# Transformer block with bidirectional gated recurrence, convolution branch, and squared-ReLU MLP

A Trainium2 kernel in Tile, and a series of changes to it. Each change is traced through the code, then its result is given.

The kernel streams weights from HBM through `raw` tiles, splits all but the `gemv` weights into an F32R high part and low part, and forms most large products from three TensorE matmuls that accumulate in PSUM banks. The foreground walks the projections in a fixed order: modulation, values, queries, forget gates, convolution and output gates, the mixing products, and four up and down passes of the MLP. Background generators carry the recurrence heads, the convolution, the readouts and the gain rows; `pump` advances up to three of them between foreground chunks by a credit in microseconds, and `finish` drives one to its end before the foreground needs it. Most activations live in 29 `page` slots, with smaller tags for head state and temporaries. Semaphores and slot waits are generated from the traced accesses, and `issue_after` places the VectorE work of a generator behind a recent weight split.

## The inputs

The reference program's inputs, by name, type and shape:

~~~text
x: float32 [1, 256, 2048]
c: float32 [1, 2048]
ctx: float32 [1, 256, 2048]
c_ctx: float32 [2048]
w_mod: float32 [1, 2048, 12288]
b_mod: float32 [1, 12288]
norm_pre_mix: float32 [1, 2048]
norm_post_mix: float32 [1, 2048]
norm_pre_mlp: float32 [1, 2048]
norm_post_mlp: float32 [1, 2048]
w_in: float32 [1, 2048, 11264]
conv_dw_w: float32 [1, 31, 1024]
conv_dw_b: float32 [1, 1024]
conv_ln_g: float32 [1, 1024]
conv_ln_b: float32 [1, 1024]
conv_pw_w: float32 [1, 1024, 2048]
hgrn_lb_logits: float32 [2, 2, 1024]
hgrn_norm_g: float32 [1, 1024]
hgrn_out_w: float32 [1, 1024, 2048]
w_out: float32 [1, 2048, 2048]
mlp_w1: float32 [1, 2048, 8192]
mlp_w2: float32 [1, 8192, 2048]
~~~

## The kernel

This version passes the check below.

~~~python
import collections
from contextlib import ExitStack
import numpy as np
import concourse.bass as bass
import concourse.tile as tile
from concourse import mybir
F32 = mybir.dt.float32
F32R = mybir.dt.float32r
I32 = mybir.dt.int32
U8 = mybir.dt.uint8
AF = mybir.ActivationFunctionType
ALU = mybir.AluOpType
P = 128
T = 256
D = 2048
KT = D // P
DH = 1024
NH = 8
CW = 31
PAD = 15
GW = 64
ROWS = T // GW
EPS = 1e-6
TW = 1024
PAGE = 1032
NPAGE = 29
AHEAD = 3
PB = 4
LIVE = 3
_PACK = [("c", 16), ("cc", 16), ("bmod", 96), ("g_pm", 16), ("g_qm", 16), ("g_pl", 16), ("g_ql", 16),
         ("dww", 8 * CW), ("dwb", 8), ("lng", 8), ("lnb", 8), ("lbl", 32), ("hng", 8), ("ident", 128), ("sel", 2)]
_OFF = {}
_o = 0
for _n, _w in _PACK:
    _OFF[_n] = (_o, _w)
    _o += _w
NPACK = _o
LEVELS = (1, 2, 4, 8, 16, 32, 64)
class Stream:
    def __init__(self, kn):
        self.kn = kn
        self.items = []
        self.done = 0
        self.ready = collections.deque()
    def add(self, ap, paged=False):
        self.items.append((ap, None, paged))
    def add_gemv(self, ap, fn):
        self.items.append((ap, fn, False))
    def prepare(self):
        ap, fn, paged = self.items[self.done]
        self.done += 1
        kn = self.kn
        nc = kn.nc
        raw = kn.wp.tile([P, TW], F32, name="raw", tag="raw", bufs=5)
        nc.sync.dma_start(raw, ap)
        if fn is not None:
            fn(raw)
            return
        if paged:
            hi, lo = (kn.page(F32R, "wpage")[:, :TW] for i in range(2))
        else:
            hi = kn.wp.tile([P, TW], F32R, name="whi", tag="whi", bufs=AHEAD)
            lo = kn.wp.tile([P, TW], F32R, name="wlo", tag="wlo", bufs=AHEAD)
        nc.scalar.activation(out=hi, in_=raw, func=AF.Copy)
        kn.los.append(nc.vector.tensor_tensor(lo, raw, hi.bitcast(F32), op=ALU.subtract))
        self.ready.append((hi, lo))
    def next(self):
        while len(self.ready) < AHEAD and self.done < len(self.items):
            self.prepare()
        while self.done < len(self.items) and self.items[self.done][1] is not None:
            self.prepare()
        return self.ready.popleft()
class Kernel:
    def __init__(self, ctx, tc, a, out):
        self.tc = tc
        self.nc = tc.nc
        self.a = a
        self.out = out
        self.wp = ctx.enter_context(tc.tile_pool(name="wp", bufs=1))
        self.pg = ctx.enter_context(tc.tile_pool(name="pg", bufs=1))
        self.sp = ctx.enter_context(tc.tile_pool(name="sp", bufs=1))
        self.cp = ctx.enter_context(tc.tile_pool(name="cp", bufs=1))
        self.ps = ctx.enter_context(tc.tile_pool(name="ps", bufs=1, space=bass.MemoryType.PSUM))
        self.bg = collections.deque()
        self.los = []
        self.credit = 0.0
    def push(self, gen):
        self.bg.append(gen)
        return gen
    def pump(self, us):
        self.credit = max(self.credit, min(self.credit + us, 3.0))
        for gen in list(self.bg)[:LIVE]:
            while self.credit > 0:
                try:
                    with self.tc.issue_after(self.los[-2].ins):
                        cost = next(gen)
                except StopIteration:
                    self.bg.remove(gen)
                    break
                if cost is None:
                    break
                self.credit -= cost
    def finish(self, gen):
        while gen in self.bg:
            self.credit = 100.0
            self.pump(0.0)
        self.credit = 0.0
    def page(self, dt, name):
        return self.pg.tile([P, PAGE], dt, name=name, tag="page", bufs=NPAGE)
    def bank(self):
        return self.ps.tile([P, 512], F32, name="bank", tag="bank", bufs=8)
    def small(self, n, name):
        if n <= T:
            return self.sp.tile([P, T], F32, name=name, tag="t1", bufs=8)[:, :n]
        if n <= 512:
            return self.sp.tile([P, 512], F32, name=name, tag="t2", bufs=8)[:, :n]
        return self.page(F32, name)[:, :n]
    def at(self, pages, b, n=1):
        return pages[b // PB][:, (b % PB) * T:(b % PB + n) * T]
    def pages(self, n, dt, name):
        return [self.page(dt, f"{name}{j}") for j in range(n)]
    def split(self, src, hi, lo):
        self.nc.scalar.activation(out=hi, in_=src, func=AF.Copy)
        self.nc.vector.tensor_tensor(lo, src, hi.bitcast(F32), op=ALU.subtract)
    def mm3(self, out, w, x, first, last):
        nc = self.nc
        nc.tensor.matmul(out, w[0], x[0], start=first, stop=False)
        nc.tensor.matmul(out, w[0], x[1], start=False, stop=False)
        nc.tensor.matmul(out, w[1], x[0], start=False, stop=last)
    def mm3r(self, out, x, w, first, last):
        nc = self.nc
        nc.tensor.matmul(out, x[0], w[0], start=first, stop=False)
        nc.tensor.matmul(out, x[0], w[1], start=False, stop=False)
        nc.tensor.matmul(out, x[1], w[0], start=False, stop=last)
    def blocks(self, n, x, nk, evac, us, group=2, first=0):
        for b0 in range(first, first + n, group):
            acc = self.bank()
            for j in range(group):
                o = acc[:, j * T:(j + 1) * T]
                for h in range(nk // 8):
                    hi, lo = self.stream.next()
                    for k8 in range(8):
                        k = 8 * h + k8
                        s = slice(k8 * P, (k8 + 1) * P)
                        self.mm3(o, (hi[:, s], lo[:, s]), x(k), k == 0, k == nk - 1)
                    if h < nk // 8 - 1 or j < group - 1:
                        self.pump(us)
            evac(b0, acc)
            self.pump(us)
    def rows(self, x, nk, evac, us):
        accs = [self.bank() for _ in range(4)]
        for k in range(nk):
            hi, lo = self.stream.next()
            for b in range(8):
                s = slice(b * P, (b + 1) * P)
                self.mm3(accs[b // 2][:, (b % 2) * T:(b % 2 + 1) * T], (hi[:, s], lo[:, s]), x(k), k == 0 and b % 2 == 0, k == nk - 1 and b % 2 == 1)
            if k < nk - 1:
                self.pump(us)
        for j in range(4):
            evac(2 * j, accs[j])
        self.pump(us)
    def tokens(self, x, evac, us):
        nc = self.nc
        for g in range(2):
            accs = [self.bank() for _ in range(4)]
            for k in range(KT):
                hi, lo = self.stream.next()
                xh, xl = x(k)
                for tb in range(2):
                    ts_ = slice(tb * P, (tb + 1) * P)
                    for j in range(2):
                        self.mm3r(accs[2 * tb + j], (xh[:, ts_], xl[:, ts_]), (hi[:, j * 512:(j + 1) * 512], lo[:, j * 512:(j + 1) * 512]), k == 0, k == KT - 1)
                if k < KT - 1:
                    self.pump(us)
            for tb in range(2):
                for j in range(2):
                    evac(tb, 2 * g + j, accs[2 * tb + j])
            self.pump(us)
    def cut(self, pages, tb, c):
        return pages[2 * tb + c // 2][:, (c % 2) * 512:(c % 2 + 1) * 512]
    def squares(self, out, src):
        junk = self.small(512, "junk")
        self.nc.scalar.activation(out=junk, in_=src, func=AF.Square, accum_out=out)
    def rstd_tok(self, parts):
        r = self.cp.tile([P, 2], F32, name="rtok", tag="rtok", bufs=4)
        self.nc.vector.tensor_reduce(r, parts.rearrange("p (t n) -> p t n", t=2), axis=mybir.AxisListType.X, op=ALU.add)
        self.rstd(r, r, 1.0 / D)
        return r
    def spread(self, cols, pages):
        nc = self.nc
        for j in range(4):
            ps = self.bank()
            for i in range(4):
                dg = self.small(P, "diag")
                nc.vector.tensor_scalar(out=dg, in0=self.v["ident"], scalar1=cols[:, 4 * j + i:4 * j + i + 1], scalar2=None, op0=ALU.mult)
                nc.tensor.matmul(ps[:, i * P:(i + 1) * P], self.ones, dg, start=True, stop=True)
            nc.scalar.copy(out=pages[j // 2][:, (j % 2) * 512:(j % 2 + 1) * 512], in_=ps)
            yield 1.4
    def rstd(self, ms, out, scale):
        nc = self.nc
        nc.scalar.activation(out=out, in_=ms, func=AF.Sqrt, scale=scale, bias=self.eps)
        nc.vector.reciprocal(out=out, in_=out)
    def run(self):
        nc, a = self.nc, self.a
        pack = self.cp.tile([P, NPACK], F32, name="pack")
        nc.sync.dma_start(pack, a["pack"])
        self.v = {n: pack[:, o:o + w] for n, (o, w) in _OFF.items()}
        v = self.v
        self.ones = self.cp.tile([P, P], F32, name="ones")
        nc.vector.memset(self.ones, 1.0)
        self.mean = self.cp.tile([P, P], F32, name="mean")
        nc.vector.memset(self.mean, 1.0 / DH)
        self.eps = self.cp.tile([P, 1], F32, name="eps")
        nc.vector.memset(self.eps, EPS)
        self.vp = []
        self.modv = self.cp.tile([P, 6 * KT], F32, name="modv")
        cc = pack[:, 0:32]
        sc = self.cp.tile([P, 32], F32, name="silu_c")
        nc.scalar.activation(out=sc, in_=cc, func=AF.Sigmoid)
        nc.vector.tensor_tensor(sc, sc, cc, op=ALU.mult)
        self.sc = sc
        s4 = self.cp.tile([P, KT * 4], F32R, name="s4")
        s4v = s4.rearrange("p (k f) -> p f k", f=4)
        for i in range(2):
            self.split(sc[:, i * 16:(i + 1) * 16], s4v[:, 2 * i, :], s4v[:, 2 * i + 1, :])
        lbl = v["lbl"].rearrange("p (d l h) -> p d l h", d=2, l=2)
        self.lb = self.cp.tile([P, 16], F32, name="lb")
        self.lbm = self.cp.tile([P, 16], F32, name="lbm")
        mx = self.cp.tile([P, 16], F32, name="lb_mx")
        e2 = self.cp.tile([P, 32], F32, name="lb_e")
        e2v = e2.rearrange("p (l d h) -> p l d h", l=2, d=2)
        mxv = mx.rearrange("p (d h) -> p d h", d=2)
        nc.vector.tensor_tensor(mxv, lbl[:, :, 0, :], lbl[:, :, 1, :], op=ALU.max)
        for l in range(2):
            nc.vector.tensor_tensor(e2v[:, l], lbl[:, :, l, :], mxv, op=ALU.subtract)
        nc.scalar.activation(out=e2, in_=e2, func=AF.Exp)
        nc.vector.tensor_tensor(mx, e2[:, 0:16], e2[:, 16:32], op=ALU.add)
        nc.vector.reciprocal(out=mx, in_=mx)
        nc.vector.tensor_tensor(self.lb, e2[:, 0:16], mx, op=ALU.mult)
        nc.vector.tensor_scalar(out=self.lbm, in0=self.lb, scalar1=-1.0, scalar2=1.0, op0=ALU.mult, op1=ALU.add)
        st = self.stream = Stream(self)
        steps = []
        n = 0
        for c in range(4):
            for which in (1, 0):
                for kq in range(8):
                    steps.append((c, which, kq))
                    st.add(a["wm0"][(4 * which + c) * 8 + kq])
                    if kq % 4 == 3 and (c, which, kq) >= (1, 0, 0) and (c, -which, kq) >= (1, -1, 7):
                        steps.append(None)
                        if n % 2 == 0:
                            st.add(a["wi0"][n // 2], paged=True)
                        n += 1
        for j in range((n + 1) // 2, 8):
            st.add(a["wi0"][j])
        gem = [(i, k, h) for i in range(4) for h in range(2) for k in range(KT)]
        gq = collections.deque(gem)
        def gemv(n):
            for _ in range(n):
                if gq:
                    i, k, h = gq.popleft()
                    st.add_gemv(a["wm1"][(i * KT + k) * 2 + h], lambda raw, i=i, k=k, h=h: self.gemv(raw, i, k, h))
        def w_in(b):
            for h in range(2):
                st.add(a["wi1"][2 * b + h])
        for j in range(8, 16):
            st.add(a["wi0"][j])
            gemv(1)
        for b in range(16, 24):
            w_in(b)
            gemv(1)
        for h in range(8):
            w_in(h)
            gemv(2)
            w_in(8 + h)
            gemv(2)
        for b in [*range(40, 48), *range(32, 40), *range(24, 32), *range(48, 80)]:
            w_in(b)
            if b % 7 < 2:
                gemv(1)
        for nm in ("who", "wpw"):
            for b in range(16):
                st.add(a[nm][b])
                if b % 2 == 0:
                    gemv(1)
        for b in range(32):
            st.add(a["wo"][b])
            if b % 2 == 0 and len(gq) > 2 * KT:
                gemv(1)
        assert len(gq) == 2 * KT
        def w1(q):
            for b in range(32):
                st.add(a["w1"][q * 32 + b])
                if b % 6 == 5:
                    gemv(1)
        def w2(q):
            for b in range(32):
                st.add(a["w2"][q * 32 + b])
                if b % 6 == 5:
                    gemv(1)
        for q in range(4):
            w1(q)
            w2(q)
        assert not gq
        bc = lambda r, n: r.rearrange("p (o t) -> p o t", o=1).broadcast_to([P, n, T])
        xt = [self.pages(4, F32, "x") for i in range(2)]
        hh, hl = ([self.pages(4, F32R, "h") for i in range(2)] for j in range(2))
        r4 = self.cp.tile([P, 4], F32, name="r4")
        def norms():
            ssq = self.cp.tile([P, 8], F32, name="ssq0")
            junk = self.page(F32, "junk")[:, :TW]
            for n in range(9):
                if n < 8:
                    i, tb, h = n // 4, n // 2 % 2, n % 2
                    nc.sync.dma_start(xt[i][2 * tb + h][:, :TW], a[("x", "ctx")[i]][tb * P:(tb + 1) * P, h * TW:(h + 1) * TW])
                if n:
                    nc.scalar.activation(out=junk, in_=xt[(n - 1) // 4][(n - 1) % 4][:, :TW], func=AF.Square, accum_out=ssq[:, n - 1:n])
                yield
            nc.vector.tensor_reduce(r4, ssq.rearrange("p (t n) -> p t n", n=2), axis=mybir.AxisListType.X, op=ALU.add)
            self.rstd(r4, r4, 1.0 / D)
            yield
        def hx(i):
            return lambda k: (self.at(hh[i], k), self.at(hl[i], k))
        A = self.cp.tile([P, 2 * KT], F32, name="A")
        Av = A.rearrange("p (i k) -> p i k", i=2)
        B = self.cp.tile([P, 2 * KT], F32, name="B")
        Bv = B.rearrange("p (i k) -> p i k", i=2)
        values = self.values(0, hx)
        turn = self.turn(xt, r4, [Av[:, 0], Av[:, 1]], [Bv[:, 0], Bv[:, 1]], hh, hl)
        def modulate(ch, which, ps):
            row = self.small(512, "row")[0:4, :]
            nc.scalar.copy(out=row, in_=ps[0:4, :])
            yield
            pt = self.bank()
            for j in range(4):
                nc.tensor.matmul(pt[:, 2 * j:2 * j + 2], row[:, j * P:(j + 1) * P], v["sel"][0:4, :], start=True, stop=True)
            dst = Av if which else Bv
            ks = slice(4 * ch, 4 * ch + 4)
            bm = v["bmod"][:, which * KT + 4 * ch:which * KT + 4 * ch + 4]
            for i in range(2):
                nc.vector.tensor_tensor(dst[:, i, ks], pt[:, 0:8].rearrange("p (j i) -> p i j", i=2)[:, i], bm, op=ALU.add)
                if which:
                    nc.vector.scalar_tensor_tensor(dst[:, i, ks], dst[:, i, ks], 1.0, v["g_pm"][:, ks], op0=ALU.add, op1=ALU.mult)
            if not which:
                yield
                next(turn)
                yield
                next(turn)
        late = iter(())
        normed = norms()
        for step in steps:
            if step is None:
                next(values)
                continue
            ch, which, kq = step
            if kq == 0:
                ps = self.bank()
            if ch == 0:
                next(normed, None)
            if kq in (1, 3, 5):
                next(late, None)
            hi, lo = st.next()
            for k2 in range(2):
                k = 2 * kq + k2
                s = slice(k2 * 512, (k2 + 1) * 512)
                w = s4[:, 4 * k:4 * k + 4]
                nc.tensor.matmul(ps[0:4, :], w, hi[:, s], start=(k == 0), stop=False)
                nc.tensor.matmul(ps[0:4, :], w, lo[:, s], start=False, stop=(k == KT - 1))
            if kq == 7:
                late = modulate(ch, which, ps)
                next(late)
        next(values)
        for _ in late:
            pass
        masks = self.cp.tile([P, 7 * P], U8, name="masks")
        mi = self.page(I32, "masks_in")[:, :7 * P]
        nc.gpsimd.dma_start(mi, a["masks"])
        nc.vector.tensor_copy(masks, mi)
        self.masks = masks.rearrange("p (l t) -> p l t", l=7)
        hlat = hx(0)
        for _ in values:
            pass
        for _ in self.values(1, hx):
            pass
        self.qp = self.pages(2, F32, "q")
        def ev_q(b, acc):
            sg = self.small(512, "sg")
            nc.scalar.activation(out=sg, in_=acc, func=AF.Sigmoid)
            nc.vector.scalar_tensor_tensor(self.at(self.qp, b, 2), acc, P ** -0.5, sg, op0=ALU.mult, op1=ALU.mult)
        self.blocks(8, hlat, KT, ev_q, 1.2)
        self.on = []
        self.osq = self.cp.tile([P, 2 * NH], F32, name="osq")
        self.ended = 0
        heads = []
        for h in range(NH):
            aL, aC = self.bank(), self.bank()
            for d in range(2):
                for hf in range(2):
                    hi, lo = st.next()
                    for i, o in ((1, aC), (0, aL)):
                        for k8 in range(8):
                            k = 8 * hf + k8
                            s = slice(k8 * P, (k8 + 1) * P)
                            self.mm3(o[:, d * T:(d + 1) * T], (hi[:, s], lo[:, s]), hx(i)(k), k == 0, k == KT - 1)
                        if (d, hf, i) != (1, 1, 0):
                            self.pump(1.95)
            e = self.page(F32, "fg")
            nc.scalar.activation(out=e[:, T:3 * T], in_=aL, func=AF.Sigmoid)
            nc.scalar.activation(out=e[:, :TW].rearrange("p (i t) -> p i t", t=T)[:, 0::3, :], in_=aC.rearrange("p (d t) -> p d t", d=2), func=AF.Sigmoid)
            heads.append(self.push(self.head(h, e, self.vp[h // 4])))
            if h > 2:
                self.finish(heads[h - 3])
            self.pump(1.95)
        cgp = self.pages(2, F32, "cg")
        def ev_cg(b, acc):
            nc.scalar.activation(out=self.at(cgp, b, 2), in_=acc, func=AF.Sigmoid)
        self.blocks(8, hlat, KT, ev_cg, 1.1)
        uh = self.pages(2, F32, "uh")
        uv = self.page(F32, "uv")
        RW = GW + 2 * PAD
        uhv = []
        for u in uh:
            nc.gpsimd.memset(u[:, :2 * ROWS * RW], 0.0)
            uhv += [u[:, j * ROWS * RW:(j + 1) * ROWS * RW].rearrange("p (r w) -> p r w", r=ROWS) for j in range(2)]
        uvv = uv[:, :4 * T].rearrange("p (b t) -> p b t", b=4)
        def ev_cv(b, acc):
            sg = self.at(cgp, b, 2)
            if b < 4:
                for j in range(2):
                    nc.vector.tensor_tensor(uhv[b + j][:, :, PAD:PAD + GW], acc[:, j * T:(j + 1) * T].rearrange("p (r w) -> p r w", r=ROWS),
                                            sg[:, j * T:(j + 1) * T].rearrange("p (r w) -> p r w", r=ROWS), op=ALU.mult)
            else:
                nc.vector.tensor_tensor(uvv[:, b - 4:b - 2, :], acc.rearrange("p (b t) -> p b t", b=2), sg.rearrange("p (b t) -> p b t", b=2), op=ALU.mult)
        self.blocks(8, hlat, KT, ev_cv, 1.1)
        conv = self.push(self.conv(uhv, uvv))
        self.sg = self.pages(2, F32, "silu_g")
        def ev_g(b, acc):
            sg = self.small(512, "sg")
            nc.scalar.activation(out=sg, in_=acc, func=AF.Sigmoid)
            for j in range(2):
                s = slice(j * T, (j + 1) * T)
                nc.vector.scalar_tensor_tensor(self.at(self.sg, b + j), acc[:, s], v["hng"][:, b + j:b + j + 1], sg[:, s], op0=ALU.mult, op1=ALU.mult)
        self.blocks(8, hlat, KT, ev_g, 1.1)
        for j in range(2):
            heads.append(self.push(self.readout(j)))
        gp = [[], []]
        def ev_gate(i):
            def ev(b, acc):
                if b % PB == 0:
                    gp[i].append(self.page(F32, "gate"))
                nc.scalar.activation(out=self.at(gp[i], b, 2), in_=acc, func=AF.Sigmoid)
            return ev
        self.blocks(16, hlat, KT, ev_gate(0), 1.1)
        self.blocks(16, hlat, KT, ev_gate(1), 1.1)
        for g in heads:
            self.finish(g)
        def ev_ho(b, acc):
            y = self.at(gp[1], b, 2)
            nc.vector.tensor_tensor(y, acc, y, op=ALU.mult)
        rx = lambda k: (self.at(self.rh, k), self.at(self.rl, k))
        self.blocks(16, rx, 8, ev_ho, 1.2)
        self.finish(conv)
        zh, zl = self.pages(4, F32R, "zh"), self.pages(4, F32R, "zl")
        def ev_pw(b, acc):
            z, y = self.at(gp[0], b, 2), self.at(gp[1], b, 2)
            nc.vector.tensor_tensor(z, acc, z, op=ALU.mult)
            nc.vector.tensor_tensor(z, z, y, op=ALU.add)
            self.split(z, self.at(zh, b, 2), self.at(zl, b, 2))
        cx = lambda k: (self.at(self.ch, k), self.at(self.cl, k))
        self.blocks(16, cx, 8, ev_pw, 1.2)
        xr = self.pages(4, F32, "xr")
        for j in range(4):
            nc.gpsimd.dma_start(xr[j][:, :TW], a["x"][(j // 2) * P:(j // 2 + 1) * P, (j % 2) * TW:(j % 2 + 1) * TW])
        yp = self.pages(4, F32, "y")
        mv = self.modv.rearrange("p (i k) -> p i k", k=KT)
        gain = self.cp.tile([P, KT], F32, name="gain")
        grow = self.pages(2, F32, "gain_row")
        ssq = self.cp.tile([P, 8], F32, name="ssq")
        def add_spread(i, g):
            nc.vector.tensor_tensor(gain, mv[:, i], v[g], op=ALU.mult)
            return self.push(self.spread(gain, grow))
        spread = add_spread(2, "g_qm")
        def ev_wo(tb, c, acc):
            self.finish(spread)
            self.squares(ssq[:, 4 * tb + c:4 * tb + c + 1], acc)
            nc.vector.tensor_tensor(self.cut(yp, tb, c), acc, grow[c // 2][:, (c % 2) * 512:(c % 2 + 1) * 512], op=ALU.mult)
        zx = lambda k: (self.at(zh, k), self.at(zl, k))
        self.tokens(zx, ev_wo, 1.4)
        A2 = self.cp.tile([P, KT], F32, name="A2")
        nc.vector.scalar_tensor_tensor(A2, mv[:, 4], 1.0, v["g_pl"], op0=ALU.add, op1=ALU.mult)
        r = self.rstd_tok(ssq)
        ssq2 = self.cp.tile([P, 8], F32, name="ssq2")
        for tb in range(2):
            for c in range(4):
                x1 = self.cut(xr, tb, c)
                nc.vector.scalar_tensor_tensor(x1, self.cut(yp, tb, c), r[:, tb:tb + 1], x1, op0=ALU.mult, op1=ALU.add)
                self.squares(ssq2[:, 4 * tb + c:4 * tb + c + 1], x1)
        r = self.rstd_tok(ssq2)
        h2h, h2l = self.pages(4, F32R, "h2h"), self.pages(4, F32R, "h2l")
        turn = self.turn([xr], r, [A2], [mv[:, 3]], [h2h], [h2l])
        next(turn)
        next(turn)
        def h2_first(k):
            if k % 2 == 0:
                next(turn, None)
            return h2x(k)
        h2x = lambda k: (self.at(h2h, k), self.at(h2l, k))
        y2 = self.pages(4, F32, "y2")
        hid = {}
        def up(q):
            uh_, ul_ = [], []
            hid[q] = (uh_, ul_)
            def ev(b, acc):
                if b % PB == 0:
                    uh_.append(self.page(F32R, "hidh"))
                    ul_.append(self.page(F32R, "hidl"))
                r = self.small(512, "relu")
                nc.scalar.activation(out=r, in_=acc, func=AF.Relu)
                sq = self.small(512, "rsq")
                nc.scalar.activation(out=sq, in_=r, func=AF.Square)
                self.split(sq, self.at(uh_, b, 2), self.at(ul_, b, 2))
            self.rows(h2x if q else h2_first, KT, ev, 1.4)
            self.blocks(8, h2x, KT, ev, 1.4, first=8)
        def down(q):
            uh_, ul_ = hid[q]
            def ev(tb, c, acc):
                y = self.cut(y2, tb, c)
                if q == 0:
                    nc.scalar.copy(out=y, in_=acc)
                elif q < 3:
                    nc.vector.tensor_tensor(y, acc, y, op=ALU.add)
                else:
                    self.finish(spread)
                    s = self.small(512, "ysum")
                    nc.vector.tensor_tensor(s, acc, y, op=ALU.add)
                    self.squares(ssq[:, 4 * tb + c:4 * tb + c + 1], s)
                    nc.vector.tensor_tensor(y, s, grow[c // 2][:, (c % 2) * 512:(c % 2 + 1) * 512], op=ALU.mult)
            self.tokens(lambda k: (self.at(uh_, k), self.at(ul_, k)), ev, 1.4)
        for q in range(3):
            up(q)
            down(q)
        up(3)
        spread = add_spread(5, "g_ql")
        down(3)
        r = self.rstd_tok(ssq)
        for tb in range(2):
            for c in range(4):
                x1 = self.cut(xr, tb, c)
                nc.vector.scalar_tensor_tensor(x1, self.cut(y2, tb, c), r[:, tb:tb + 1], x1, op0=ALU.mult, op1=ALU.add)
                nc.sync.dma_start(self.out[tb * P:(tb + 1) * P, c * 512:(c + 1) * 512], x1)
    def turn(self, xs, r, A, B, hh, hl):
        nc = self.nc
        dg = self.small(2 * P * len(xs), "diag")
        for j in range(2 * len(xs)):
            nc.vector.tensor_scalar(out=dg[:, j * P:(j + 1) * P], in0=self.v["ident"], scalar1=r[:, j:j + 1], scalar2=None, op0=ALU.mult)
        for k in range(0, KT, 2):
            for i, x in enumerate(xs):
                ps = self.bank()
                for j in range(2):
                    for tb in range(2):
                        o = (k + j) % 8 * P
                        nc.tensor.matmul(ps[:, j * T + tb * P:j * T + (tb + 1) * P], x[2 * tb + k // 8][:, o:o + P], dg[:, (2 * i + tb) * P:(2 * i + tb + 1) * P],
                                         start=True, stop=True)
                t = self.small(512, "turned")
                for j in range(2):
                    nc.scalar.activation(out=t[:, j * T:(j + 1) * T], in_=ps[:, j * T:(j + 1) * T], func=AF.Identity, scale=A[i][:, k + j:k + j + 1], bias=B[i][:, k + j:k + j + 1])
                self.split(t, self.at(hh[i], k, 2), self.at(hl[i], k, 2))
            yield
    def gemv(self, raw, i, k, h):
        nc = self.nc
        if k == 0:
            self.accv = self.page(F32, "gacc")
        acc = self.accv[:, :TW]
        s = self.sc[:, k:k + 1]
        if k == 0:
            nc.vector.tensor_scalar(out=acc, in0=raw, scalar1=s, scalar2=None, op0=ALU.mult)
        else:
            nc.vector.scalar_tensor_tensor(acc, raw, s, acc, op0=ALU.mult, op1=ALU.add)
        if k == KT - 1:
            self.bg.appendleft(self.gathered(acc, (2 + i) * KT + 8 * h))
    def gathered(self, acc, o):
        yield None
        nc = self.nc
        ps = self.bank()
        for j in range(8):
            nc.tensor.matmul(ps[:, j:j + 1], acc[:, j * P:(j + 1) * P], self.ones[:, 0:1], start=True, stop=True)
        nc.vector.tensor_tensor(self.modv[:, o:o + 8], ps[:, 0:8], self.v["bmod"][:, o:o + 8], op=ALU.add)
    def values(self, ch, hx):
        nc = self.nc
        accs = [self.bank() for _ in range(4)]
        for kq in range(8):
            hi, lo = self.stream.next()
            for k2 in range(2):
                k = 2 * kq + k2
                s = slice(k2 * 512, (k2 + 1) * 512)
                for i in range(2):
                    xh, xl = hx(i)(k)
                    for tb in range(2):
                        ts_ = slice(tb * P, (tb + 1) * P)
                        o = accs[2 * i + tb]
                        nc.tensor.matmul(o, xh[:, ts_], hi[:, s], start=(k == 0), stop=False)
                        nc.tensor.matmul(o, xh[:, ts_], lo[:, s], start=False, stop=False)
                        nc.tensor.matmul(o, xl[:, ts_], hi[:, s], start=False, stop=(k == KT - 1))
                if k2 == 0:
                    yield
            if kq == 7:
                self.vp.append(self.pages(2, F32, f"v{ch}"))
                for i in range(2):
                    for tb in range(2):
                        nc.scalar.copy(out=self.vp[ch][i][:, tb * 512:(tb + 1) * 512], in_=accs[2 * i + tb])
            yield
    def head(self, h, e, vp):
        nc = self.nc
        ev = e[:, :TW].rearrange("p (i t) -> p i t", t=T)
        for d in range(2):
            s = e[:, 2 * d * T:2 * (d + 1) * T]
            nc.vector.tensor_scalar(out=s, in0=s, scalar1=self.lbm[:, 8 * d + h:8 * d + h + 1], scalar2=self.lb[:, 8 * d + h:8 * d + h + 1],
                                    op0=ALU.mult, op1=ALU.add)
        yield 0.7
        x6 = self.sp.tile([P, 6 * T], F32, name="x6", tag="x6", bufs=2)
        nc.scalar.activation(out=x6[:, 0:2 * T], in_=e[:, 0:2 * T], func=AF.Copy, scale=-1.0, bias=1.0)
        nc.scalar.activation(out=x6[:, 4 * T:6 * T], in_=e[:, 2 * T:4 * T], func=AF.Copy, scale=-1.0, bias=1.0)
        q = self.at(self.qp, h)
        nc.vector.tensor_tensor(x6[:, 2 * T:4 * T].rearrange("p (i t) -> p i t", t=T), ev[:, 2:0:-1, :],
                                q.rearrange("p (o t) -> p o t", o=1).broadcast_to([P, 2, T]), op=ALU.mult)
        ks = self.small(T, "ksum")
        nc.vector.tensor_tensor(ks, x6[:, T:2 * T], x6[:, 4 * T:5 * T], op=ALU.add)
        yield 1.0
        sc = self.small(512, "sc")
        sc4 = sc.rearrange("p (c t) -> p c t", c=4)
        def halves(o, step, n, m):
            return bass.AP(x6.tensor, x6.offset + o, [x6.ap[0], [2 * m, n // (2 * m)], [step + m, 2], [1, m]])
        for n, m in enumerate((0, 1, 2, 4, 8, 16, 32, 64, 128)):
            if 0 < m < 128:
                left = self.small(T, "left")
                nc.scalar.copy(out=left.rearrange("p (n s m) -> p n s m", s=2, m=m), in_=halves(T, 3 * T, T, m))
            yield None
            ps = self.bank()
            for b in range(2):
                if m == 0:
                    w, r = ks[:, b * P:(b + 1) * P], q[:, b * P:(b + 1) * P]
                elif m < 128:
                    w, r = left[:, b * P:(b + 1) * P], halves(2 * T + b * P, T, P, m)
                else:
                    w = x6[:, T:T + P] if b == 0 else x6[:, 4 * T + P:5 * T]
                    r = x6[:, 3 * T + P:4 * T] if b == 0 else x6[:, 2 * T:2 * T + P]
                nc.tensor.matmul(ps[:, b * P:(b + 1) * P], w, r, start=True, stop=True)
            pv = ps[:, :T].rearrange("p (b t) -> p b t", b=2)
            if m == 0:
                nc.scalar.copy(out=sc4[:, 0::3, :], in_=pv)
            elif m == 128:
                nc.scalar.copy(out=sc4[:, 1:3, :], in_=pv)
            else:
                nc.vector.copy_predicated(sc4[:, 0::3, :], self.masks[:, n - 1:n, :].broadcast_to([P, 2, P]), pv)
            if m == 0:
                continue
            lo = x6[:, 0:3 * T].rearrange("p (n w) -> p n w", w=2 * m)[:, :, 0:m]
            hi = x6[:, 3 * T:6 * T].rearrange("p (n w) -> p n w", w=2 * m)[:, :, m:2 * m]
            d = e[:, 0:4 * T].rearrange("p (n w) -> p n w", w=2 * m)
            nb = 3 * T // (2 * m)
            no = T // (2 * m)
            nc.vector.tensor_tensor(lo, lo, d[:, 0:nb, m:m + 1].broadcast_to([P, nb, m]), op=ALU.mult)
            nc.vector.tensor_tensor(hi, hi, d[:, no:no + nb, 0:1].broadcast_to([P, nb, m]), op=ALU.mult)
            if m < 128:
                nc.vector.tensor_tensor(d[:, :, 0:1], d[:, :, 0:1], d[:, :, m:m + 1], op=ALU.mult)
            yield 1.4
        yield None
        pt = self.bank()
        for j, o in enumerate((0, P, 5 * T, 5 * T + P)):
            nc.tensor.transpose(out=pt[:, j * P:(j + 1) * P], in_=x6[:, o:o + P], identity=self.v["ident"])
        kt = self.small(512, "kt")
        nc.scalar.copy(out=kt, in_=pt)
        yield None
        c = (h % 4) * P
        ps = self.bank()
        for d in range(2):
            for tb in range(2):
                nc.tensor.matmul(ps[:, d * P:(d + 1) * P], kt[:, (2 * d + tb) * P:(2 * d + tb + 1) * P],
                                 vp[1][:, tb * 512 + c:tb * 512 + c + P], start=(tb == 0), stop=(tb == 1))
        st = self.small(T, "state")
        nc.scalar.copy(out=st, in_=ps[:, 0:T])
        yield None
        po = self.bank()
        for tb in range(2):
            o = po[:, tb * P:(tb + 1) * P]
            for d in range(2):
                nc.tensor.matmul(o, x6[:, (3 - d) * T + tb * P:(3 - d) * T + (tb + 1) * P], st[:, d * P:(d + 1) * P], start=(d == 0), stop=False)
            for sb in range(2):
                nc.tensor.matmul(o, sc[:, sb * T + tb * P:sb * T + (tb + 1) * P], vp[0][:, sb * 512 + c:sb * 512 + c + P], start=False, stop=(sb == 1))
        if h % PB == 0:
            self.on.append(self.page(F32, "o"))
        o = self.at(self.on, h)
        nc.scalar.copy(out=o, in_=po[:, :T])
        for tb in range(2):
            junk = self.small(P, "junk")
            nc.scalar.activation(out=junk, in_=o[:, tb * P:(tb + 1) * P], func=AF.Square, accum_out=self.osq[:, 2 * h + tb:2 * h + tb + 1])
        self.ended += 1
    def readout(self, j):
        nc = self.nc
        while self.ended < 4 * (j + 1):
            yield None
        r = self.osq[:, 8 * j:8 * j + 8]
        self.rstd(r, r, 1.0 / P)
        if j == 0:
            self.rh, self.rl = self.pages(2, F32R, "rh"), self.pages(2, F32R, "rl")
        for h in range(4 * j, 4 * j + 4):
            o = self.at(self.on, h)
            dg = self.small(T, "diag")
            for tb in range(2):
                nc.vector.tensor_scalar(out=dg[:, tb * P:(tb + 1) * P], in0=self.v["ident"], scalar1=self.osq[:, 2 * h + tb:2 * h + tb + 1], scalar2=None, op0=ALU.mult)
            yield 0.4
            yield None
            ps = self.bank()
            for tb in range(2):
                nc.tensor.matmul(ps[:, tb * P:(tb + 1) * P], o[:, tb * P:(tb + 1) * P], dg[:, tb * P:(tb + 1) * P], start=True, stop=True)
            nc.vector.tensor_tensor(o, ps[:, :T], self.at(self.sg, h), op=ALU.mult)
            self.split(o, self.at(self.rh, h), self.at(self.rl, h))
            yield 0.8
    def conv(self, uhv, uvv):
        nc, v = self.nc, self.v
        y = self.pages(2, F32, "conv")
        dww = v["dww"].rearrange("p (b w) -> p b w", b=8)
        out = lambda b: self.at(y, b).rearrange("p (r w) -> p r w", r=ROWS)
        n = 0
        for w in (PAD, *(w for w in range(CW) if w != PAD)):
            for b in range(4):
                src, c = uhv[b][:, :, w:w + GW], dww[:, b, w:w + 1]
                if w == PAD:
                    nc.vector.tensor_scalar(out=out(b), in0=src, scalar1=c, scalar2=v["dwb"][:, b:b + 1], op0=ALU.mult, op1=ALU.add)
                else:
                    nc.vector.scalar_tensor_tensor(out(b), src, c, out(b), op0=ALU.mult, op1=ALU.add)
                n += 1
                if n % 4 == 0:
                    yield 1.6
        for b in range(4, 8):
            o, u = out(b), uvv[:, b - 4, :].rearrange("p (r w) -> p r w", r=ROWS)
            nc.vector.tensor_scalar(out=o, in0=u, scalar1=dww[:, b, PAD:PAD + 1], scalar2=v["dwb"][:, b:b + 1], op0=ALU.mult, op1=ALU.add)
            for dr in (-3, -2, -1, 1, 2, 3):
                r0, r1 = max(0, -dr), min(ROWS, ROWS - dr)
                nc.vector.scalar_tensor_tensor(o[:, r0:r1], u[:, r0 + dr:r1 + dr], dww[:, b, PAD + dr:PAD + dr + 1], o[:, r0:r1], op0=ALU.mult, op1=ALU.add)
            yield 1.6
        bc = lambda r: r.rearrange("p (o t) -> p o t", o=1).broadcast_to([P, PB, T])
        kt_ = lambda pg: pg[:, :TW].rearrange("p (b t) -> p b t", b=PB)
        def mean(src):
            m = self.bank()
            for j in range(2):
                red = self.small(T, "lnred")
                nc.vector.tensor_reduce(red, kt_(src[j]).rearrange("p b t -> p t b"), axis=mybir.AxisListType.X, op=ALU.add)
                nc.tensor.matmul(m[:, :T], self.mean, red, start=(j == 0), stop=(j == 1))
            return m
        m = mean(y)
        yield 2.2
        mu = self.small(T, "lnmu")
        nc.scalar.copy(out=mu, in_=m[:, :T])
        for j in range(2):
            nc.vector.tensor_tensor(kt_(y[j]), kt_(y[j]), bc(mu), op=ALU.subtract)
        yield 2.2
        sq = self.pages(2, F32, "lnsq")
        for j in range(2):
            nc.scalar.activation(out=sq[j][:, :TW], in_=y[j][:, :TW], func=AF.Square)
        m = mean(sq)
        yield 2.2
        self.rstd(m[:, :T], mu, 1.0)
        for j in range(2):
            nc.vector.tensor_tensor(kt_(y[j]), kt_(y[j]), bc(mu), op=ALU.mult)
        yield 2.2
        for b in range(8):
            o = self.at(y, b)
            nc.vector.tensor_scalar(out=o, in0=o, scalar1=v["lng"][:, b:b + 1], scalar2=v["lnb"][:, b:b + 1], op0=ALU.mult, op1=ALU.add)
        yield 1.6
        self.ch, self.cl = self.pages(2, F32R, "convh"), self.pages(2, F32R, "convl")
        for b in range(0, 8, 2):
            o, e = self.at(y, b, 2), self.at(sq, b, 2)
            nc.scalar.activation(out=e, in_=o, func=AF.Sigmoid)
            nc.vector.tensor_tensor(o, o, e, op=ALU.mult)
            self.split(o, self.at(self.ch, b, 2), self.at(self.cl, b, 2))
            yield 1.2
_IN = [("pack", (P, NPACK), F32), ("x", (T, D), F32), ("ctx", (T, D), F32), ("masks", (P, 7 * P), I32),
       ("wm0", (64, P, TW), F32), ("wm1", (128, P, TW), F32), ("wi0", (16, P, TW), F32), ("wi1", (160, P, TW), F32),
       ("wpw", (16, P, TW), F32), ("who", (16, P, TW), F32), ("wo", (32, P, TW), F32), ("w1", (128, P, TW), F32), ("w2", (128, P, TW), F32)]
def _masks():
    i = np.arange(P)
    s, t = i[:, None], i[None, :]
    out = []
    for m in LEVELS:
        out.append((s // (2 * m) == t // (2 * m)) & (s // m != t // m))
    return np.concatenate([o.astype(np.int32) for o in out], axis=1)
def kernel(x, c, ctx, c_ctx, w_mod, b_mod, norm_pre_mix, norm_post_mix, norm_pre_mlp, norm_post_mlp,
           w_in, conv_dw_w, conv_dw_b, conv_ln_g, conv_ln_b, conv_pw_w, hgrn_lb_logits, hgrn_norm_g,
           hgrn_out_w, w_out, mlp_w1, mlp_w2):
    import concourse.bacc as bacc
    from concourse.bass_utils import run_bass_kernel_spmd
    f = lambda v: np.ascontiguousarray(np.asarray(v))
    cols = lambda v: f(v).reshape(-1, P).T
    def cb(w):
        w = f(w)
        kt, n = w.shape[0] // P, w.shape[1] // P
        return w.reshape(kt // 8, 8, P, n, P).transpose(3, 0, 2, 1, 4).reshape(-1, P, TW)
    def rows(w):
        n = w.shape[0] // P
        return w.reshape(n, P, 2, TW).transpose(2, 0, 1, 3).reshape(-1, P, TW)
    def both(w):
        n = w.shape[0] // P
        return np.concatenate([w[:, :TW].reshape(n, P, TW), cb(w[:, TW:])], axis=0)
    def row(w):
        w = f(w)
        return w.reshape(8, 2, P, w.shape[1] // 512, 512).transpose(3, 0, 2, 1, 4).reshape(-1, P, TW)
    sel = np.zeros((P, 2), np.float32)
    sel[0:2, 0] = 1.0
    sel[2:4, 1] = 1.0
    parts = {
        "c": cols(c), "cc": cols(c_ctx), "bmod": cols(b_mod), "g_pm": cols(norm_pre_mix), "g_qm": cols(norm_post_mix),
        "g_pl": cols(norm_pre_mlp), "g_ql": cols(norm_post_mlp),
        "dww": f(conv_dw_w)[0].reshape(CW, 8, P).transpose(2, 1, 0).reshape(P, 8 * CW),
        "dwb": cols(conv_dw_b), "lng": cols(conv_ln_g), "lnb": cols(conv_ln_b), "lbl": cols(hgrn_lb_logits), "hng": cols(hgrn_norm_g),
        "ident": np.eye(P, dtype=np.float32), "sel": sel,
    }
    wm, wi, w1, w2 = f(w_mod)[0], f(w_in)[0], f(mlp_w1)[0], f(mlp_w2)[0]
    arrays = {
        "pack": np.concatenate([parts[n] for n, _ in _PACK], axis=1),
        "x": f(x)[0],
        "ctx": f(ctx)[0],
        "masks": _masks(),
        "wm0": row(wm[:, :2 * D]),
        "wm1": wm[:, 2 * D:].reshape(KT, P, 4, 2, TW).transpose(2, 0, 3, 1, 4).reshape(-1, P, TW),
        "wi0": row(wi[:, :DH]),
        "wi1": cb(wi[:, DH:]),
        "wpw": cb(f(conv_pw_w)[0]),
        "who": cb(f(hgrn_out_w)[0]),
        "wo": rows(f(w_out)[0]),
        "w1": np.concatenate([both(w1[:, i * D:(i + 1) * D]) for i in range(4)], axis=0),
        "w2": np.concatenate([rows(w2[i * D:(i + 1) * D]) for i in range(4)], axis=0),
    }
    arrays = {k: np.ascontiguousarray(v) for k, v in arrays.items()}
    nc = bacc.Bacc("TRN2", target_bir_lowering=False, num_devices=1)
    a = {n: nc.dram_tensor(n, s, dt, kind="ExternalInput").ap() for n, s, dt in _IN}
    out = nc.dram_tensor("out", (T, D), F32, kind="ExternalOutput").ap()
    with tile.TileContext(nc) as tc, ExitStack() as ctx_:
        Kernel(ctx_, tc, a, out).run()
    r = run_bass_kernel_spmd(nc, [arrays], core_ids=[0])
    o = np.asarray(r.results[0]["out"])
    return o.reshape(1, T, D)
~~~

## The check

Each version is built for the chip and then run in the instruction-level simulator with its race detector on. The run must end, and the outputs must be finite and agree with the reference within bounds. A version can fail by a data race (a PSUM bank conflict among them), a semaphore race, a deadlock, NaN or inf, wrong values, a read of memory that it has not written, or a refusal by the build. The simulator fills memory that was never written with NaN and refuses most reads of bytes that still belong to an earlier tile. Tile gives a tile its slot at its first write; tiles of one tag take their slots in the order in which the code first writes them, while other ready work may be reordered; a deadlock over slots is found when the kernel is built.

## Change 1, to the kernel above

~~~diff
--- before.py
+++ after.py
@@ -92,7 +92,10 @@
         for gen in list(self.bg)[:LIVE]:
             while self.credit > 0:
                 try:
-                    with self.tc.issue_after(self.los[-2].ins):
+                    if True:
+                        with self.tc.issue_after(self.los[-1 - 1].ins):
+                            cost = next(gen)
+                    else:
                         cost = next(gen)
                 except StopIteration:
                     self.bg.remove(gen)
@@ -699,23 +702,24 @@
         nc = self.nc
         while self.ended < 4 * (j + 1):
             yield None
-        r = self.osq[:, 8 * j:8 * j + 8]
-        self.rstd(r, r, 1.0 / P)
+        o, ms = self.on[j][:, :TW], self.page(F32, "oms")[:, :TW]
+        nc.scalar.activation(out=ms, in_=o, func=AF.Square)
+        yield None
+        for i in range(2):
+            s = ms[:, i * 512:(i + 1) * 512]
+            ps = self.bank()
+            nc.tensor.matmul(ps, self.ones, s, start=True, stop=True)
+            nc.scalar.activation(out=s, in_=ps, func=AF.Sqrt, scale=1.0 / P, bias=self.eps)
+            nc.vector.reciprocal(out=s, in_=s)
+            yield 3.3
+        nc.vector.tensor_tensor(o, o, ms, op=ALU.mult)
+        yield 1.1
+        nc.vector.tensor_tensor(o, o, self.sg[j][:, :TW], op=ALU.mult)
+        yield 1.1
         if j == 0:
             self.rh, self.rl = self.pages(2, F32R, "rh"), self.pages(2, F32R, "rl")
-        for h in range(4 * j, 4 * j + 4):
-            o = self.at(self.on, h)
-            dg = self.small(T, "diag")
-            for tb in range(2):
-                nc.vector.tensor_scalar(out=dg[:, tb * P:(tb + 1) * P], in0=self.v["ident"], scalar1=self.osq[:, 2 * h + tb:2 * h + tb + 1], scalar2=None, op0=ALU.mult)
-            yield 0.4
-            yield None
-            ps = self.bank()
-            for tb in range(2):
-                nc.tensor.matmul(ps[:, tb * P:(tb + 1) * P], o[:, tb * P:(tb + 1) * P], dg[:, tb * P:(tb + 1) * P], start=True, stop=True)
-            nc.vector.tensor_tensor(o, ps[:, :T], self.at(self.sg, h), op=ALU.mult)
-            self.split(o, self.at(self.rh, h), self.at(self.rl, h))
-            yield 0.8
+        self.split(o, self.rh[j][:, :TW], self.rl[j][:, :TW])
+        yield 1.1
     def conv(self, uhv, uvv):
         nc, v = self.nc, self.v
         y = self.pages(2, F32, "conv")
~~~

The change rewrites readout to square `self.on[j]` into an `oms` page, sum it with `self.ones` matmuls, and normalise and gate in place, without diagonal matmuls; head is untouched. Two things are to be checked: whether the partitions of `self.on[j]` hold the axis that the `self.ones` matmul and `self.sg[j]` assume, and whether the `page` tag has a slot for `oms` when it is first written.

In `head`, which is untouched, the stationary operands of the last matmuls are slices of `x6` and `sc` whose 128 columns are tokens. The Trainium skill's page "TensorE: Matmul & The Clock Gate" states that a matmul computes `lhsT.T @ rhs`, so `po` and its copy in `self.on` hold tokens on partitions and value channels in columns. `self.sg[j]`, evacuated in `ev_g`, holds channels on partitions and tokens in columns.

The `self.ones` matmul sums over partitions. It adds the squares of 128 tokens of one channel, where the norm needs the 128 channels of one token. The removed `dg` matmul had `o` as stationary operand and so also transposed it; nothing does that now. The gate multiplies mismatched elements, and `rx` contracts tokens as channels.

When `oms` is written, the pages with a later use are 8 of `hh[0]` and `hl[0]`, at most 8 gates, 4 of `self.ch` and `self.cl`, at most 2 `gacc` and 3 per readout: 28 of 29. All shapes agree, so finite but wrong values reach `out`.

Verdict: it gives wrong values.

Result: the version gave wrong values.

~~~text
output 0 (1, 256, 2048): relative error 6.380e-01 (under 2e-2 is asked for); farthest at (0, 195, 1605): 3.5316720008850098 for -7.936386585235596
~~~

## Change 2, to the kernel above

~~~diff
--- before.py
+++ after.py
@@ -450,8 +450,8 @@
                     gp[i].append(self.page(F32, "gate"))
                 nc.scalar.activation(out=self.at(gp[i], b, 2), in_=acc, func=AF.Sigmoid)
             return ev
-        self.blocks(16, hlat, KT, ev_gate(0), 1.1)
-        self.blocks(16, hlat, KT, ev_gate(1), 1.1)
+        self.blocks(16, hlat, KT, ev_gate(0), 1.2)
+        self.blocks(16, hlat, KT, ev_gate(1), 1.2)
         for g in heads:
             self.finish(g)
         def ev_ho(b, acc):
@@ -681,19 +681,14 @@
         nc.scalar.copy(out=st, in_=ps[:, 0:T])
         yield None
         po = self.bank()
-        for tb in range(2):
-            o = po[:, tb * P:(tb + 1) * P]
-            for d in range(2):
-                nc.tensor.matmul(o, x6[:, (3 - d) * T + tb * P:(3 - d) * T + (tb + 1) * P], st[:, d * P:(d + 1) * P], start=(d == 0), stop=False)
-            for sb in range(2):
-                nc.tensor.matmul(o, sc[:, sb * T + tb * P:sb * T + (tb + 1) * P], vp[0][:, sb * 512 + c:sb * 512 + c + P], start=False, stop=(sb == 1))
+        o = po[:, :T]
+        for d in range(2):
+            nc.tensor.matmul(o, st[:, d * P:(d + 1) * P], x6[:, (3 - d) * T:(4 - d) * T], start=(d == 0), stop=False)
+        for sb in range(2):
+            nc.tensor.matmul(o, vp[0][:, sb * 512 + c:sb * 512 + c + P], sc[:, sb * T:(sb + 1) * T], start=False, stop=(sb == 1))
         if h % PB == 0:
             self.on.append(self.page(F32, "o"))
-        o = self.at(self.on, h)
-        nc.scalar.copy(out=o, in_=po[:, :T])
-        for tb in range(2):
-            junk = self.small(P, "junk")
-            nc.scalar.activation(out=junk, in_=o[:, tb * P:(tb + 1) * P], func=AF.Square, accum_out=self.osq[:, 2 * h + tb:2 * h + tb + 1])
+        nc.scalar.copy(out=self.at(self.on, h), in_=o)
         self.ended += 1
     def readout(self, j):
         nc = self.nc
~~~

The change swaps the operands of head's final matmuls, drops its `accum_out` squares, and raises the pump amount of the gate blocks to 1.2. Two things are to be checked: whether every column of `self.osq` that `readout` reads has been written, and whether the layout that head now copies into `self.on` is the one that the `dg` matmul in `readout` expects.

`self.osq` has 16 columns, two per head. Its only writers ahead of `rstd` were the two Square activations per head with `accum_out=self.osq[:, 2 * h + tb:2 * h + tb + 1]`, and the change removes them. No memset or DMA touches the tile. `readout` still takes `r = self.osq[:, 8 * j:8 * j + 8]` once four heads have ended, and calls `self.rstd(r, r, 1.0 / P)`. The Sqrt activation there has `r` as both input and output, so the first instruction that ever names `osq` reads eight columns that nothing has written. The run breaks at that read.

The layout is a second fault. With `st` and `vp[0]` stationary, `po` holds value channels on partitions and tokens in columns. The `dg` matmul in `readout` still has `o` as stationary operand, so it would turn the data token-major, against the channel-major `self.sg`, and scale channels by per-token factors. That matmul needs `dg`, which reads `osq` after `rstd`, so the unwritten read is met first.

Verdict: it reads memory that it has not written, or goes out of bounds.

Result: the version read memory that it had not written, or went out of bounds.

~~~text
RuntimeError: Attempt to read data for sbuf tensor osq_2120 (id: 397) accessed memory that's uninitialized
~~~

## Change 3, to the kernel above

~~~diff
--- before.py
+++ after.py
@@ -92,7 +92,10 @@
         for gen in list(self.bg)[:LIVE]:
             while self.credit > 0:
                 try:
-                    with self.tc.issue_after(self.los[-2].ins):
+                    if True:
+                        with self.tc.issue_after(self.los[-1 - 1].ins):
+                            cost = next(gen)
+                    else:
                         cost = next(gen)
                 except StopIteration:
                     self.bg.remove(gen)
@@ -389,7 +392,6 @@
             nc.vector.scalar_tensor_tensor(self.at(self.qp, b, 2), acc, P ** -0.5, sg, op0=ALU.mult, op1=ALU.mult)
         self.blocks(8, hlat, KT, ev_q, 1.2)
         self.on = []
-        self.osq = self.cp.tile([P, 2 * NH], F32, name="osq")
         self.ended = 0
         heads = []
         for h in range(NH):
@@ -681,41 +683,37 @@
         nc.scalar.copy(out=st, in_=ps[:, 0:T])
         yield None
         po = self.bank()
-        for tb in range(2):
-            o = po[:, tb * P:(tb + 1) * P]
-            for d in range(2):
-                nc.tensor.matmul(o, x6[:, (3 - d) * T + tb * P:(3 - d) * T + (tb + 1) * P], st[:, d * P:(d + 1) * P], start=(d == 0), stop=False)
-            for sb in range(2):
-                nc.tensor.matmul(o, sc[:, sb * T + tb * P:sb * T + (tb + 1) * P], vp[0][:, sb * 512 + c:sb * 512 + c + P], start=False, stop=(sb == 1))
+        o = po[:, :T]
+        for d in range(2):
+            nc.tensor.matmul(o, st[:, d * P:(d + 1) * P], x6[:, (3 - d) * T:(4 - d) * T], start=(d == 0), stop=False)
+        for sb in range(2):
+            nc.tensor.matmul(o, vp[0][:, sb * 512 + c:sb * 512 + c + P], sc[:, sb * T:(sb + 1) * T], start=False, stop=(sb == 1))
         if h % PB == 0:
             self.on.append(self.page(F32, "o"))
-        o = self.at(self.on, h)
-        nc.scalar.copy(out=o, in_=po[:, :T])
-        for tb in range(2):
-            junk = self.small(P, "junk")
-            nc.scalar.activation(out=junk, in_=o[:, tb * P:(tb + 1) * P], func=AF.Square, accum_out=self.osq[:, 2 * h + tb:2 * h + tb + 1])
+        nc.scalar.copy(out=self.at(self.on, h), in_=o)
         self.ended += 1
     def readout(self, j):
         nc = self.nc
         while self.ended < 4 * (j + 1):
             yield None
-        r = self.osq[:, 8 * j:8 * j + 8]
-        self.rstd(r, r, 1.0 / P)
+        o, ms = self.on[j][:, :TW], self.page(F32, "oms")[:, :TW]
+        nc.scalar.activation(out=ms, in_=o, func=AF.Square)
+        yield None
+        for i in range(2):
+            s = ms[:, i * 512:(i + 1) * 512]
+            ps = self.bank()
+            nc.tensor.matmul(ps, self.ones, s, start=True, stop=True)
+            nc.scalar.activation(out=s, in_=ps, func=AF.Sqrt, scale=1.0 / P, bias=self.eps)
+            nc.vector.reciprocal(out=s, in_=s)
+            yield 3.3
+        nc.vector.tensor_tensor(o, o, ms, op=ALU.mult)
+        yield 1.1
+        nc.vector.tensor_tensor(o, o, self.sg[j][:, :TW], op=ALU.mult)
+        yield 1.1
         if j == 0:
             self.rh, self.rl = self.pages(2, F32R, "rh"), self.pages(2, F32R, "rl")
-        for h in range(4 * j, 4 * j + 4):
-            o = self.at(self.on, h)
-            dg = self.small(T, "diag")
-            for tb in range(2):
-                nc.vector.tensor_scalar(out=dg[:, tb * P:(tb + 1) * P], in0=self.v["ident"], scalar1=self.osq[:, 2 * h + tb:2 * h + tb + 1], scalar2=None, op0=ALU.mult)
-            yield 0.4
-            yield None
-            ps = self.bank()
-            for tb in range(2):
-                nc.tensor.matmul(ps[:, tb * P:(tb + 1) * P], o[:, tb * P:(tb + 1) * P], dg[:, tb * P:(tb + 1) * P], start=True, stop=True)
-            nc.vector.tensor_tensor(o, ps[:, :T], self.at(self.sg, h), op=ALU.mult)
-            self.split(o, self.at(self.rh, h), self.at(self.rl, h))
-            yield 0.8
+        self.split(o, self.rh[j][:, :TW], self.rl[j][:, :TW])
+        yield 1.1
     def conv(self, uhv, uvv):
         nc, v = self.nc, self.v
         y = self.pages(2, F32, "conv")
~~~

The change swaps the operands of head's final matmuls, removes `osq`, and makes readout normalise whole pages through an `oms` page and `self.ones` matmuls. Two things are to be checked: whether `self.on[j]` holds channels on partitions and tokens in the order of `self.sg[j]`, and whether the 29 `page` slots admit `oms` without a circular wait between tiles.

`st` holds key channels on partitions and value channels in columns, and `vp[0]` holds source tokens on partitions. As stationary operands they put value channels on the partitions of `po`; the moving operands `x6[:, (3 - d) * T:(4 - d) * T]` and `sc[:, sb * T:(sb + 1) * T]` supply 256 tokens in order. `self.at(self.on, h)` thus matches `self.sg`, where block b is head b, channel-major, in 256 columns. The `self.ones` matmul sums the 128 channels of each token over 512 columns, one bank, and `scale=1.0 / P` makes it the mean. No reader of `osq` remains.

The last two heads owe 17.8 of credit after their loop, and the `ev_cg` and `ev_cv` pumps supply 35.2, so all heads end before the readouts are pushed. `conv` never yields None, so `oms` is first written after it ends. Pages with a later use are 8 of `hh[0]` and `hl[0]`, at most 8 gates, 4 of `self.ch` and `self.cl`, at most 2 `gacc`, and per readout 3: `on`, `sg`, `oms` before the split, `on`, `rh`, `rl` at it. That is 28 of 29, so each slot wait looks only backward in code.

Verdict: it passes the check.

Result: the version passed the check.

## Change 4, on top of change 3

~~~diff
--- before.py
+++ after.py
@@ -88,7 +88,7 @@
         self.bg.append(gen)
         return gen
     def pump(self, us):
-        self.credit = max(self.credit, min(self.credit + us, 3.0))
+        self.credit = max(self.credit, min(self.credit + us, 6.0))
         for gen in list(self.bg)[:LIVE]:
             while self.credit > 0:
                 try:
~~~

The change raises the ceiling on `self.credit` in `pump` from 3.0 to 6.0, so that more background generator steps can be emitted in one call. Two things are to be checked: whether the resulting first-write order of `page`, `bank` and `t2` tiles leaves every slot wait satisfiable, and whether each generator's results are written in code order before the foreground reads them.

Data edges and the `issue_after` edge point back in code order, so a slot wait can close a circle only where a tag has more tiles with later uses than slots. `page` stays within 28 of 29: the head loop has at most 16 of `hh` and `hl`, 4 `vp`, 2 `qp`, 2 `fg`, 2 `on` and 2 `gacc`; the MLP has 4 `xr`, 8 of `h2h` and `h2l`, 4 `y2`, 8 hidden, 2 `grow` and 2 `gacc`. All four `spread` steps, 5.6, now fit one pump, yet each copies its `bank` out before yielding, beside four accumulators of eight. `t2` holds two `sc` and two `kt` of eight. For `x6`, two slots, `finish` zeroes the credit from head 3 on, and head h - 2 has always ended before head h takes its second step.

`for g in heads` with `self.finish(g)` precedes `rx`, `self.finish(conv)` precedes `cx`, and `self.finish(spread)` precedes each `grow` read. The last `gathered` before `A2` is appended at k = 12 of the second `wo` group; the pumps at 12 and 13 have positive credit and complete it.

Verdict: it passes the check.

Result: the version passed the check.

## Change 5, on top of change 3

~~~diff
--- before.py
+++ after.py
@@ -88,7 +88,7 @@
         self.bg.append(gen)
         return gen
     def pump(self, us):
-        self.credit = max(self.credit, min(self.credit + us, 3.0))
+        self.credit = max(self.credit, min(self.credit + us, 1.5))
         for gen in list(self.bg)[:LIVE]:
             while self.credit > 0:
                 try:
~~~

The change lowers the ceiling on `self.credit` in `pump` from 3.0 to 1.5, so that less unused credit carries over to background generators. Two things are to be checked: whether `gathered`, which no `finish` call names, writes each part of `self.modv` before its readers, and whether the new first-write order of `page` and `bank` tiles leaves every slot wait satisfiable.

`gathered` needs two calls of `next` and costs no credit, and `appendleft` puts it first. The last part that `A2` reads is appended at k = 12 of the second `wo` group, and two pumps with positive credit follow; the part for `g_ql` is complete within `up(3)`. `self.modv` is ordered.

A head costs 0.7 + 1.0 + 8 × 1.4 = 12.9, while its eight pumps now supply at most 11.6 through head 5, so heads lag. When head 5 is pushed, `finish` zeroes the credit and the pump sets 1.5. Head 3 writes `kt` and head 4 a `left`, each yielding None, so head 5 takes two steps and writes `x6` and `ks`. `page` and `bank` have free slots then, but both `x6` slots belong to heads 3 and 4.

Head 3's `st` and head 4's next `left` share tag `t1` with `ks` and must be written after it. `ks` reads head 5's `x6`, which waits for a slot; head 3 frees its slot only after `po`, which reads `st`. The circle closes. Head 7's `aC` follows `po` in `bank` order, so its weights keep all three `whi`, the fourth waits, and loads fill `raw`.

Verdict: it deadlocks.

Result: the version deadlocked.

~~~text
DeadlockException: Deadlock detected!
Tile x6_3960 (needed by I-3961, InstActivation from kernel.py::623) is waiting for a slot of tag 'x6' (without tag= or offset=, a tile's tag is its name) of pool 'sp' (bufs=2); all of that tag's slots are held by x6_3386, x6_3712.
Tile whi_4391 (needed by I-4393, InstActivation from kernel.py::64) is waiting for a slot of tag 'whi' (without tag= or offset=, a tile's tag is its name) of pool 'wp' (bufs=3); all of that tag's slots are held by whi_4145, whi_4217, whi_4298.
Tile raw_4727 (needed by I-4728, InstDMACopy from kernel.py::55) is waiting for a slot of tag 'raw' (without tag= or offset=, a tile's tag is its name) of pool 'wp' (bufs=5); all of that tag's slots are held by raw_4389, raw_4491, raw_4554, raw_4644, raw_4688.
[cut]
~~~

## Change 6, to the kernel above

~~~diff
--- before.py
+++ after.py
@@ -27,7 +27,7 @@
 AHEAD = 3
 PB = 4
 LIVE = 3
-_PACK = [("c", 16), ("cc", 16), ("bmod", 96), ("g_pm", 16), ("g_qm", 16), ("g_pl", 16), ("g_ql", 16),
+_PACK = [("c", 16), ("cc", 16), ("bmod", 96), ("g_pm", 16), ("g_pl", 16),
          ("dww", 8 * CW), ("dwb", 8), ("lng", 8), ("lnb", 8), ("lbl", 32), ("hng", 8), ("ident", 128), ("sel", 2)]
 _OFF = {}
 _o = 0
@@ -186,16 +186,6 @@
         self.nc.vector.tensor_reduce(r, parts.rearrange("p (t n) -> p t n", t=2), axis=mybir.AxisListType.X, op=ALU.add)
         self.rstd(r, r, 1.0 / D)
         return r
-    def spread(self, cols, pages):
-        nc = self.nc
-        for j in range(4):
-            ps = self.bank()
-            for i in range(4):
-                dg = self.small(P, "diag")
-                nc.vector.tensor_scalar(out=dg, in0=self.v["ident"], scalar1=cols[:, 4 * j + i:4 * j + i + 1], scalar2=None, op0=ALU.mult)
-                nc.tensor.matmul(ps[:, i * P:(i + 1) * P], self.ones, dg, start=True, stop=True)
-            nc.scalar.copy(out=pages[j // 2][:, (j % 2) * 512:(j % 2 + 1) * 512], in_=ps)
-            yield 1.4
     def rstd(self, ms, out, scale):
         nc = self.nc
         nc.scalar.activation(out=out, in_=ms, func=AF.Sqrt, scale=scale, bias=self.eps)
@@ -208,6 +198,9 @@
         v = self.v
         self.ones = self.cp.tile([P, P], F32, name="ones")
         nc.vector.memset(self.ones, 1.0)
+        self.ones_r = self.cp.tile([P, P], F32R, name="ones_r")
+        nc.scalar.copy(out=self.ones_r, in_=self.ones)
+        self.grow, self.grow_gen = {}, {}
         self.mean = self.cp.tile([P, P], F32, name="mean")
         nc.vector.memset(self.mean, 1.0 / DH)
         self.eps = self.cp.tile([P, 1], F32, name="eps")
@@ -253,7 +246,7 @@
                         n += 1
         for j in range((n + 1) // 2, 8):
             st.add(a["wi0"][j])
-        gem = [(i, k, h) for i in range(4) for h in range(2) for k in range(KT)]
+        gem = [(i, k, h) for i in (1, 2, 0, 3) for h in range(2) for k in range(KT)]
         gq = collections.deque(gem)
         def gemv(n):
             for _ in range(n):
@@ -285,7 +278,7 @@
                     gemv(1)
         for b in range(32):
             st.add(a["wo"][b])
-            if b % 2 == 0 and len(gq) > 2 * KT:
+            if b % 3 < 2 and len(gq) > 2 * KT:
                 gemv(1)
         assert len(gq) == 2 * KT
         def w1(q):
@@ -473,17 +466,13 @@
             nc.gpsimd.dma_start(xr[j][:, :TW], a["x"][(j // 2) * P:(j // 2 + 1) * P, (j % 2) * TW:(j % 2 + 1) * TW])
         yp = self.pages(4, F32, "y")
         mv = self.modv.rearrange("p (i k) -> p i k", k=KT)
-        gain = self.cp.tile([P, KT], F32, name="gain")
-        grow = self.pages(2, F32, "gain_row")
         ssq = self.cp.tile([P, 8], F32, name="ssq")
-        def add_spread(i, g):
-            nc.vector.tensor_tensor(gain, mv[:, i], v[g], op=ALU.mult)
-            return self.push(self.spread(gain, grow))
-        spread = add_spread(2, "g_qm")
+        def gain_row(i, c):
+            self.finish(self.grow_gen[i, c // 2])
+            return self.grow[i, c // 2][:, (c % 2) * 512:(c % 2 + 1) * 512]
         def ev_wo(tb, c, acc):
-            self.finish(spread)
             self.squares(ssq[:, 4 * tb + c:4 * tb + c + 1], acc)
-            nc.vector.tensor_tensor(self.cut(yp, tb, c), acc, grow[c // 2][:, (c % 2) * 512:(c % 2 + 1) * 512], op=ALU.mult)
+            nc.vector.tensor_tensor(self.cut(yp, tb, c), acc, gain_row(0, c), op=ALU.mult)
         zx = lambda k: (self.at(zh, k), self.at(zl, k))
         self.tokens(zx, ev_wo, 1.4)
         A2 = self.cp.tile([P, KT], F32, name="A2")
@@ -530,17 +519,15 @@
                 elif q < 3:
                     nc.vector.tensor_tensor(y, acc, y, op=ALU.add)
                 else:
-                    self.finish(spread)
                     s = self.small(512, "ysum")
                     nc.vector.tensor_tensor(s, acc, y, op=ALU.add)
                     self.squares(ssq[:, 4 * tb + c:4 * tb + c + 1], s)
-                    nc.vector.tensor_tensor(y, s, grow[c // 2][:, (c % 2) * 512:(c % 2 + 1) * 512], op=ALU.mult)
+                    nc.vector.tensor_tensor(y, s, gain_row(1, c), op=ALU.mult)
             self.tokens(lambda k: (self.at(uh_, k), self.at(ul_, k)), ev, 1.4)
         for q in range(3):
             up(q)
             down(q)
         up(3)
-        spread = add_spread(5, "g_ql")
         down(3)
         r = self.rstd_tok(ssq)
         for tb in range(2):
@@ -577,7 +564,34 @@
         else:
             nc.vector.scalar_tensor_tensor(acc, raw, s, acc, op0=ALU.mult, op1=ALU.add)
         if k == KT - 1:
-            self.bg.appendleft(self.gathered(acc, (2 + i) * KT + 8 * h))
+            o = (2 + i) * KT + 8 * h
+            if i in (1, 2):
+                self.bg.appendleft(self.gathered(acc, o))
+            else:
+                gen = self.gain_row(acc, i // 3, h)
+                self.bg.appendleft(gen)
+                self.grow_gen[i // 3, h] = gen
+    def gain_row(self, acc, i, h):
+        nc = self.nc
+        g, b = self.page(F32, "gain")[:, :TW], self.page(F32, "bias")[0:1, :TW]
+        nc.gpsimd.dma_start(b, self.a["bgain"][2 * i + h:2 * i + h + 1, :])
+        nc.gpsimd.dma_start(g, self.a["gain"][2 * i + h:2 * i + h + 1, :].partition_broadcast(P))
+        yield None
+        nc.vector.tensor_tensor(acc[0:1, :], acc[0:1, :], b, op=ALU.add)
+        parts = []
+        for j in range(2):
+            parts.append([self.sp.tile([P, 512], F32R, name="gpart", tag="t2", bufs=8) for i in range(2)])
+            self.split(acc[:, j * 512:(j + 1) * 512], *parts[j])
+            yield 1.2
+        yield None
+        row = self.grow[i, h] = self.page(F32, "gain_row")[:, :TW]
+        for j in range(2):
+            ps = self.bank()
+            for n, w in enumerate(parts[j]):
+                nc.tensor.matmul(ps, self.ones_r, w, start=(n == 0), stop=(n == 1))
+            s = slice(j * 512, (j + 1) * 512)
+            nc.vector.tensor_tensor(row[:, s], ps, g[:, s], op=ALU.mult)
+            yield 0.6
     def gathered(self, acc, o):
         yield None
         nc = self.nc
@@ -775,7 +789,7 @@
             nc.vector.tensor_tensor(o, o, e, op=ALU.mult)
             self.split(o, self.at(self.ch, b, 2), self.at(self.cl, b, 2))
             yield 1.2
-_IN = [("pack", (P, NPACK), F32), ("x", (T, D), F32), ("ctx", (T, D), F32), ("masks", (P, 7 * P), I32),
+_IN = [("pack", (P, NPACK), F32), ("x", (T, D), F32), ("ctx", (T, D), F32), ("bgain", (4, TW), F32), ("gain", (4, TW), F32), ("masks", (P, 7 * P), I32),
        ("wm0", (64, P, TW), F32), ("wm1", (128, P, TW), F32), ("wi0", (16, P, TW), F32), ("wi1", (160, P, TW), F32),
        ("wpw", (16, P, TW), F32), ("who", (16, P, TW), F32), ("wo", (32, P, TW), F32), ("w1", (128, P, TW), F32), ("w2", (128, P, TW), F32)]
 def _masks():
~~~

The change replaces `spread` with a `gain_row` generator that builds gain rows from `gacc` and two new inputs, reorders `gem`, and drops `g_qm` and `g_ql` from `_PACK`. Two things are to be checked: whether the `page` tag can hold the `gain`, `bias` and `gain_row` tiles without a circular wait, and whether `arrays` supplies every input that `_IN` declares, `bgain` and `gain` included.

`gain_row` first takes `gain` and `bias` pages beside its `gacc`; the `gain_row` page is written only after the `bias` add and both splits of `acc`. The fullest stretch with these pages is in the MLP: 4 `xr`, 8 of `h2h` and `h2l`, 4 `y2` and 8 hidden pages make 24. In `down(1)`, the old and the next `gacc`, `gain` and `bias` bring at most 28. In `up(3)`, the first finished row, `gacc`, `gain` and `bias` also bring at most 28. With 29 slots every page wait looks only at earlier code, so no circle forms.

`_IN` declares 15 tensors, `("bgain", (4, TW), F32)` and `("gain", (4, TW), F32)` among them. The `arrays` dictionary has 13 keys and neither of these two; the unused `g_qm` and `g_ql` in `parts` do no harm, since `pack` follows `_PACK`. Nothing in the kernel writes the two inputs, so the simulator's fill of NaN stays in them. The first generator built for i = 0, h = 0 starts with `nc.gpsimd.dma_start(b, self.a["bgain"][2 * i + h:2 * i + h + 1, :])`. It reads one row of 1024 elements, all NaN, before the `gain` load is reached.

Verdict: it produces NaN or inf.

Result: the version produced NaN or inf.

~~~text
NonfiniteError: bgain has 1024 nan elements, 100%
~~~
